# Cross-attention value transposes and PSUM bank plan, a Vector/GpSimd re-split of the residual update with its semaphore counts, and a new tap schedule for the long convolution

A Trainium2 kernel in raw Bass, reviewed for correctness before it was run.

## The reference

~~~python
import math
import jax, jax.numpy as jnp
from jax import lax
import numpy as np
D_MODEL = 1024
BATCH = 1
SEQ = 512
DEPTH = 2
CHUNK = 64
MEM_LEN = 256
N_MIXERS = 4
GROUP_W = D_MODEL // N_MIXERS
POOL_GROUPS = 4
POOL_CH = GROUP_W // POOL_GROUPS
POOL_WINDOWS = (2, 4, 8, 16)
SCONV_W = 3
DIFF_HEADS = 4
DIFF_DV = GROUP_W // DIFF_HEADS
DIFF_DK = DIFF_DV // 2
ROT_DIMS = DIFF_DK // 4
ROPE_THETA = 500000.0
CONF_W = 31
X_HEADS = 4
X_HD = D_MODEL // X_HEADS
D_FF = ((8 * D_MODEL // 3 + 127) // 128) * 128
Q_BLOCK = 128
EPS = 1e-6
POOL_COLS = GROUP_W
SCONV_COLS = 3 * GROUP_W
DIFF_COLS = 3 * GROUP_W
CONF_COLS = 2 * GROUP_W
IN_COLS = POOL_COLS + SCONV_COLS + DIFF_COLS + CONF_COLS
SPLITS = [POOL_COLS, POOL_COLS + SCONV_COLS, POOL_COLS + SCONV_COLS + DIFF_COLS]
kernel_name = "hybrid_parallel_group_streaming_encoder"
def rms_norm(x, g):
    x32 = x.astype(jnp.float32)
    y = x32 * lax.rsqrt(jnp.mean(x32 * x32, axis=-1, keepdims=True) + EPS)
    return (y * g.astype(jnp.float32)).astype(x.dtype)
def layer_norm(x, g, b):
    x32 = x.astype(jnp.float32)
    mu = jnp.mean(x32, axis=-1, keepdims=True)
    xc = x32 - mu
    y = xc * lax.rsqrt(jnp.mean(xc * xc, axis=-1, keepdims=True) + EPS)
    return (y * g.astype(jnp.float32) + b.astype(jnp.float32)).astype(x.dtype)
def swiglu(h, w_gate, w_up, w_down):
    return (jax.nn.silu(h @ w_gate) * (h @ w_up)) @ w_down
def causal_depthwise_conv(u, w):
    k = w.shape[0]
    return lax.conv_general_dilated(
        u, w[:, None, :].astype(u.dtype), window_strides=(1,), padding=[(k - 1, 0)],
        dimension_numbers=("NWC", "WIO", "NWC"), feature_group_count=u.shape[-1])
def pool_mixer(u, pool_w, pool_scale):
    b, s, _ = u.shape
    ug = u.reshape(b, s, POOL_GROUPS, POOL_CH)
    u32 = ug.astype(jnp.float32)
    cs = jnp.cumsum(u32, axis=1)
    t = jnp.arange(s)
    means = []
    for g, w in enumerate(POOL_WINDOWS):
        c = cs[:, :, g]
        lo = jnp.pad(c, ((0, 0), (w, 0), (0, 0)))[:, :s]
        cnt = jnp.minimum(t + 1, w).astype(jnp.float32)
        means.append((c - lo) / cnt[None, :, None])
    mixed = (jnp.stack(means, axis=2) - u32).astype(u.dtype)
    y = jnp.einsum("bsgc,gcd->bsgd", mixed, pool_w)
    return y.reshape(b, s, GROUP_W) * pool_scale
def partial_rope(x, cos, sin):
    half = ROT_DIMS // 2
    xr = x[..., :ROT_DIMS].astype(jnp.float32)
    x1, x2 = xr[..., :half], xr[..., half:]
    c = cos[:, :, None, None, :]
    s = sin[:, :, None, None, :]
    rot = jnp.concatenate([x1 * c - x2 * s, x2 * c + x1 * s], axis=-1)
    return jnp.concatenate([rot.astype(x.dtype), x[..., ROT_DIMS:]], axis=-1)
def diff_attention(q, k, v, lam):
    b, s = q.shape[:2]
    nb = s // Q_BLOCK
    qb = jnp.moveaxis(q.reshape(b, nb, Q_BLOCK, DIFF_HEADS, 2, DIFF_DK), 1, 0)
    kpos = jnp.arange(s)
    scale = DIFF_DK ** -0.5
    def block(args):
        qblk, i = args
        sc = jnp.einsum("bqhcd,bkhcd->bchqk", qblk, k).astype(jnp.float32) * scale
        qpos = i * Q_BLOCK + jnp.arange(Q_BLOCK)
        limit = (qpos // CHUNK + 1) * CHUNK
        mask = kpos[None, :] < limit[:, None]
        sc = jnp.where(mask, sc, -jnp.inf)
        p = jax.nn.softmax(sc, axis=-1)
        a = p[:, 0] - lam * p[:, 1]
        return jnp.einsum("bhqk,bkhd->bqhd", a.astype(v.dtype), v)
    o = lax.map(block, (qb, jnp.arange(nb)))
    return jnp.moveaxis(o, 0, 1).reshape(b, s, DIFF_HEADS, DIFF_DV)
def setup_inputs(seed: int = 0) -> dict:
    key = jax.random.key(seed)
    ks = iter(jax.random.split(key, 64))
    def nrm(shape, scale):
        return scale * jax.random.normal(next(ks), shape, jnp.float32)
    def gain(shape):
        return 1.0 + nrm(shape, 0.02)
    L, D, F, G = DEPTH, D_MODEL, D_FF, GROUP_W
    return {
        "x": nrm((BATCH, SEQ, D), 1.0),
        "mem": nrm((BATCH, MEM_LEN, D), 1.0),
        "positions": jnp.broadcast_to(jnp.arange(SEQ, dtype=jnp.int32), (BATCH, SEQ)),
        "f1_pre_g": gain((L, D)),
        "f1_w_gate": nrm((L, D, F), D ** -0.5),
        "f1_w_up": nrm((L, D, F), D ** -0.5),
        "f1_w_down": nrm((L, F, D), F ** -0.5),
        "f1_post_g": gain((L, D)),
        "mix_pre_g": gain((L, D)),
        "w_in": nrm((L, D, IN_COLS), D ** -0.5),
        "pool_w": nrm((L, POOL_GROUPS, POOL_CH, POOL_CH), POOL_CH ** -0.5),
        "pool_scale": gain((L, G)),
        "sconv_w": nrm((L, SCONV_W, G), SCONV_W ** -0.5),
        "lam_q1": nrm((L, DIFF_DK), 0.1),
        "lam_k1": nrm((L, DIFF_DK), 0.1),
        "lam_q2": nrm((L, DIFF_DK), 0.1),
        "lam_k2": nrm((L, DIFF_DK), 0.1),
        "diff_subln_g": gain((L, DIFF_DV)),
        "conf_dw_w": nrm((L, CONF_W, G), CONF_W ** -0.5),
        "conf_dw_b": nrm((L, G), 0.02),
        "conf_ln_g": gain((L, G)),
        "conf_ln_b": nrm((L, G), 0.02),
        "w_o": nrm((L, D, D), D ** -0.5),
        "mix_post_g": gain((L, D)),
        "x_pre_g": gain((L, D)),
        "x_mem_g": gain((L, D)),
        "x_wq": nrm((L, D, D), D ** -0.5),
        "x_wk": nrm((L, D, D), D ** -0.5),
        "x_wv": nrm((L, D, D), D ** -0.5),
        "x_wo": nrm((L, D, D), D ** -0.5),
        "x_post_g": gain((L, D)),
        "f2_pre_g": gain((L, D)),
        "f2_w_gate": nrm((L, D, F), D ** -0.5),
        "f2_w_up": nrm((L, D, F), D ** -0.5),
        "f2_w_down": nrm((L, F, D), F ** -0.5),
        "f2_post_g": gain((L, D)),
    }
def reference(x, mem, positions,
              f1_pre_g, f1_w_gate, f1_w_up, f1_w_down, f1_post_g,
              mix_pre_g, w_in, pool_w, pool_scale, sconv_w,
              lam_q1, lam_k1, lam_q2, lam_k2, diff_subln_g,
              conf_dw_w, conf_dw_b, conf_ln_g, conf_ln_b, w_o, mix_post_g,
              x_pre_g, x_mem_g, x_wq, x_wk, x_wv, x_wo, x_post_g,
              f2_pre_g, f2_w_gate, f2_w_up, f2_w_down, f2_post_g):
    b, s, d = x.shape
    m_len = mem.shape[1]
    inv_freq = ROPE_THETA ** (-jnp.arange(0, ROT_DIMS, 2, dtype=jnp.float32) / ROT_DIMS)
    ang = positions.astype(jnp.float32)[..., None] * inv_freq
    cos, sin = jnp.cos(ang), jnp.sin(ang)
    for l in range(DEPTH):
        h = rms_norm(x, f1_pre_g[l])
        x = x + 0.5 * rms_norm(swiglu(h, f1_w_gate[l], f1_w_up[l], f1_w_down[l]), f1_post_g[l])
        h = rms_norm(x, mix_pre_g[l])
        z = h @ w_in[l]
        za, zb, zc, zd = jnp.split(z, SPLITS, axis=-1)
        ya = pool_mixer(za, pool_w[l], pool_scale[l])
        xs, bg, cg = jnp.split(zb, 3, axis=-1)
        yb = bg * causal_depthwise_conv(cg * xs, sconv_w[l])
        zq, zk, zv = jnp.split(zc, 3, axis=-1)
        q = partial_rope(zq.reshape(b, s, DIFF_HEADS, 2, DIFF_DK), cos, sin)
        k = partial_rope(zk.reshape(b, s, DIFF_HEADS, 2, DIFF_DK), cos, sin)
        v = zv.reshape(b, s, DIFF_HEADS, DIFF_DV)
        lambda_init = 0.8 - 0.6 * math.exp(-0.3 * l)
        lam = (jnp.exp(jnp.sum(lam_q1[l].astype(jnp.float32) * lam_k1[l].astype(jnp.float32)))
               - jnp.exp(jnp.sum(lam_q2[l].astype(jnp.float32) * lam_k2[l].astype(jnp.float32)))
               + lambda_init)
        o = diff_attention(q, k, v, lam)
        yc = (rms_norm(o, diff_subln_g[l]) * (1.0 - lambda_init)).reshape(b, s, GROUP_W)
        ga, gg = jnp.split(zd, 2, axis=-1)
        u = ga * jax.nn.sigmoid(gg)
        u = causal_depthwise_conv(u, conf_dw_w[l]) + conf_dw_b[l]
        yd = jax.nn.silu(layer_norm(u, conf_ln_g[l], conf_ln_b[l]))
        y = jnp.concatenate([ya, yb, yc, yd], axis=-1) @ w_o[l]
        x = x + rms_norm(y, mix_post_g[l])
        h = rms_norm(x, x_pre_g[l])
        mn = rms_norm(mem, x_mem_g[l])
        qx = (h @ x_wq[l]).reshape(b, s, X_HEADS, X_HD)
        kx = (mn @ x_wk[l]).reshape(b, m_len, X_HEADS, X_HD)
        vx = (mn @ x_wv[l]).reshape(b, m_len, X_HEADS, X_HD)
        sc = jnp.einsum("bshd,bmhd->bhsm", qx, kx).astype(jnp.float32) * (X_HD ** -0.5)
        p = jax.nn.softmax(sc, axis=-1)
        ox = jnp.einsum("bhsm,bmhd->bshd", p.astype(vx.dtype), vx).reshape(b, s, d) @ x_wo[l]
        x = x + rms_norm(ox, x_post_g[l])
        h = rms_norm(x, f2_pre_g[l])
        x = x + 0.5 * rms_norm(swiglu(h, f2_w_gate[l], f2_w_up[l], f2_w_down[l]), f2_post_g[l])
    return x
_drawn_inputs = setup_inputs
def setup_inputs(seed=0):
    import zlib
    import numpy as np
    out = dict(_drawn_inputs(seed))
    spreads = {}
    factors = {'f1_pre_g': 2.69,
     'f1_post_g': 3.856,
     'pool_scale': 5.801,
     'lam_q2': 3.022,
     'diff_subln_g': 6.017,
     'conf_dw_b': 3.923,
     'conf_ln_g': 7.132,
     'conf_ln_b': 8.0,
     'mix_post_g': 3.094,
     'x_pre_g': 3.68,
     'x_post_g': 3.664,
     'f2_pre_g': 5.297,
     'f2_post_g': 22.463}
    for name, (base, spread) in spreads.items():
        noise = np.random.default_rng([zlib.crc32(name.encode()), seed]).standard_normal(out[name].shape)
        drawn = base * np.exp(spread * noise) if base else spread * noise
        out[name] = __import__('jax').numpy.asarray(drawn.astype(out[name].dtype))
    for name, factor in factors.items():
        out[name] = (out[name] * factor).astype(out[name].dtype)
    return out
~~~

## The kernel before

This version passed the check below.

Parts that the change does not touch are left out, as marked.

~~~python
import math
from contextlib import ExitStack
import numpy as np
import concourse.bass as bass
from concourse import mybir
F32, F32R, I32 = mybir.dt.float32, mybir.dt.float32r, mybir.dt.int32
ALU, ACT, AX = mybir.AluOpType, mybir.ActivationFunctionType, mybir.AxisListType
P, D, SEQ, DEPTH, MEM, FF = 128, 1024, 512, 2, 256, 2816
KD, KF, KFH = D // P, FF // P, FF // P // 2
EPS = 1e-6
POOL_WINDOWS = (2, 4, 8, 16)
SCW, CFW = 3, 31
DIFF_DK, DIFF_DV, DIFF_H, X_H, X_HD, CHUNK = 32, 64, 4, 4, 256, 64
ROT, THETA = DIFF_DK // 4, 500000.0
QB = SEQ // P
SIZES = (("f1gu", 2 * KF), ("f1dn", 2 * KD), ("kx", KD), ("win", 18), ("wo", KD), ("vx", KD),
         ("qx", KD), ("xo", KD), ("f2gu", 2 * KF), ("f2dn", 2 * KD))
BASE, NB = {}, 0
for _n, _k in SIZES:
    BASE[_n] = NB
    NB += _k
DT, NDT = {}, 0
# ... lines 23 to 26 left out
NAT = 2 * KD
RING = 2
WARM_UP = 6
PAR, NPAR = {}, 0
# ... lines 31 to 35 left out
    NPAR += _k
C_ID, C_FREQ, C_SIGN, C_INVW, C_EDGE, C_ROW = 0, 128, 129, 130, 132, 164
NCONST = C_ROW + 128 + CHUNK
NTH, NSQ = {"PRE1": 1, "MEM": 2, "PRE2": 3, "LN": 4, "PRE3": 5, "PRE4": 6}, 6
(S_PRE1, S_MEM, S_POST1, S_PRE2, S_LN, S_POST2, S_PRE3, S_POST3, S_PRE4, S_POST4), NSTAT = range(10), 10
MIX_ORDER = (2, 3, 6, 7, 0, 1, 4, 5)
H_PRE1, H_PRE2, H_MIX, H_PRE3, H_OX, H_PRE4, NH = 0, 8, 16, 22, 30, 38, 46
POST = {"f1dn": (S_POST1, 0), "wo": (S_POST2, 1), "xo": (S_POST3, 2), "f2dn": (S_POST4, 3)}
NY = KD - 1
XD = {S_PRE2: 0, S_PRE3: 4, S_PRE4: 8, S_PRE1: 11}
NXD, NXP, X0 = 14, 2, 3
NUNIT = QB * DIFF_H
DIFF_SCALE, X_SCALE = DIFF_DK ** -0.5, X_HD ** -0.5
def build(nc, x_d, mem_d, pos_d, w8_d, wd_d, par_d, poolw_d, lam_d, const_d, out_d):
    ctx = ExitStack()
    with ctx:
        place = [(nc.sbuf_base + 63) // 64 * 64]
        def at(name, shape, dt, where=None):
            n = int(np.prod(shape[1:])) * 4
            off = place[0] if where is None else where
# ... lines 56 to 118 left out
        PAD = POOL_WINDOWS[-1]
# ... lines 120 to 148 left out
        ps = ctx.enter_context(nc.psum_tensor("ps", [P, 8, 512], F32))
        B_STAT, B_BC = 6, 7
        O_BANK = [0] * (QB - 1) + [6]
        def sem(name):
            return ctx.enter_context(nc.semaphore(name))
# ... lines 154 to 182 left out
        def _(sp):
            sp.dma_start(par_all[:, 0:DEPTH, :], par_d).then_inc(consts_in, 16)
            sp.dma_start(const[:], const_d).then_inc(consts_in, 16)
            sp.dma_start(lam_in[:], lam_d.to_broadcast([P, DEPTH * 4 * DIFF_DK])
                         .rearrange("p (l a k) -> p l a k", l=DEPTH, a=4)).then_inc(consts_in, 16)
            sp.dma_start(x[:, 0:KD // 2, :], x_d[:, 0:KD // 2, :]).then_inc(x_in[0], 16)
            with sp.Fori(0, DEPTH) as l:
                def load(p, s, kc, src):
                    sp.wait_ge(w_lo_done, 2 * p + s + 1)
                    sp.dma_start(w_in_f32[:, s, 0:kc, :], src.rearrange("p (k m) -> p k m", k=kc))\
                        .then_inc(w_loaded[s], 16)
# ... lines 194 to 200 left out
                for s in range(2):
                    load(l * (NB // 2) + BASE["f1dn"] // 2, s, KFH,
                         wd_d[bass.ds(l * 4 * KD + s, 1), :, :].rearrange("a p n -> (a p) n"))
                sp.wait_ge(w_used, l * NB + 2 * KF + RING)
                sp.dma_start(mem_f32[:], mem_d).then_inc(mem_in, 16)
                sp.dma_start(pos_i[:], pos_d.to_broadcast([P, SEQ])).then_inc(pos_in, 16)
                loads(BASE["f1dn"] + 2, 2 * KD - 2, KFH, wd_d, 2)
                loads(BASE["kx"], KD, KD, w8_d, 2 * KF)
                sp.wait_ge(stat_sum, l * NSTAT + S_POST1 + 1)
                sp.dma_start(poolw[:], poolw_d[bass.ds(l, 1), :, :, :].rearrange("a p t n -> (a p) t n"))\
                    .then_inc(poolw_in, 16)
                loads(BASE["win"], BASE["f2dn"] - BASE["win"], KD, w8_d, 2 * KF + KD)
                loads(BASE["f2dn"], 2 * KD, KFH, wd_d, 2 * KD)
            for i in (0, 1, 3, 2):
                if i == KD // 2 - 1:
                    sp.wait_ge(x_ready_p, DEPTH * NXP + 1)
                else:
                    sp.wait_ge(x_ready, (DEPTH - 1) * NXD + XD[S_PRE1] + X0 + i + 1)
                sp.dma_start(out_d[:, 2 * i:2 * i + 2, :], x[:, 2 * i:2 * i + 2, :]).then_inc(stored, 16)
            sp.wait_ge(stored, 16 * (KD // 2))
        @block.tensor
        def _(pe):
            pe.sem_inc(w_used, RING)
            pe.wait_ge(setup_p, 1)
            for _ in range(WARM_UP):
                pe.matmul(ps[:, 5, :], ones[:, :], ones[:].rearrange("p (o n) -> p o n", o=1)
                          .to_broadcast([P, SEQ // P, P]), start=True, stop=True)
            with pe.Fori(0, DEPTH) as l:
                def product(bank, width, p, kcs, rhs, first, last, chunk=None, order=None, at_chunk=None):
                    s = p[1]
                    n_k = kcs[1] - kcs[0]
                    pe.wait_ge(w_hi_done, 2 * p[0] + s + 1)
                    for i, k in enumerate(order or range(n_k)):
                        if chunk is not None:
                            pe.wait_ge(h_lo_done, chunk + k + 1)
                        if at_chunk is not None:
                            at_chunk(k)
# ... lines 238 to 241 left out
                    for k in range(n_k):
                        mm = pe.matmul(ps[:, bank, 0:width], w_lo[:, s, k, :], rhs(kcs[0] + k)[0],
                                       start=False, stop=(last and k == n_k - 1))
                    mm.then_inc(w_used, 1)
                def keep_warm(n):
                    for _ in range(n):
                        pe.matmul(ps[:, 5, :], ones[:, :], ones[:].rearrange("p (o n) -> p o n", o=1)
                                  .to_broadcast([P, SEQ // P, P]), start=True, stop=True)
                def project(name, n_tiles, rhs, inputs, width=SEQ, inputs_kf=None, chunk=None, after=(None, None),
                            order=None, at_chunk=None):
                    by_act = name in ("kx", "vx")
                    peel = after != (None, None) or at_chunk is not None
                    def tile(j, s, chunk=None, bank=None):
# ... lines 255 to 257 left out
                        elif by_act:
                            pe.wait_ge(act_tiles, l * NAT + (KD if name == "vx" else 0) + 2 * j + s + 1)
                        else:
                            pe.wait_ge(dve_tiles, l * NDT + DT[name] + 2 * j + s + 1)
# ... lines 262 to 329 left out
                def scores(n):
# ... lines 331 to 338 left out
                    for c in range(2):
# ... lines 340 to 345 left out
                        mm = pe.matmul(ps[:, bank, keys - CHUNK:keys], mask[r:r + 1, 0:P],
                                       mask[r:r + 1, P:P + CHUNK], start=False, stop=True)
                    mm.then_inc(a_s, 1)
                def mix_transpose(n):
                    pe.wait_ge(a_mix, l * NUNIT + n + 1)
                    if n >= 1:
                        pe.wait_ge(a_trc, l * NUNIT + n)
                    for k in range(n // DIFF_H + 1):
                        mm = pe.transpose(ps[:, 6, k * P:(k + 1) * P], amix[:, n % 2, k * P:(k + 1) * P], ident)
                    mm.then_inc(a_tr, 1)
                def values(n):
                    qb, h = n // DIFF_H, n % DIFF_H
# ... lines 358 to 362 left out
                    for k in range(qb + 1):
                        mm = pe.matmul(ps[:, (7, 1)[qb % 2], h * DIFF_DV:(h + 1) * DIFF_DV],
                                       amix_t[:, n % 2, k * P:(k + 1) * P], v[:, k, h * DIFF_DV:(h + 1) * DIFF_DV],
                                       start=(k == 0), stop=(k == qb))
                    mm.then_inc(a_pv, 1)
                def out_transpose(qb):
                    pe.wait_ge(o_out, l * QB + qb + 1)
                    if 1 <= qb < QB - 1:
                        pe.wait_ge(yc_lo, l * QB + qb)
                    for t in range(2):
                        mm = pe.transpose(ps[:, O_BANK[qb], t * P:(t + 1) * P], oc[:, t * P:(t + 1) * P], ident)
                    mm.then_inc(o_tr, 1)
                for t in range(NUNIT + 3):
                    if t < NUNIT:
# ... lines 377 to 395 left out
                def mixed_chunk(k):
                    if k == MIX_ORDER[2]:
                        out_transpose(QB - 1)
                    if k in MIX_ORDER[:6]:
                        pe.wait_ge(h_lo_done, l * NH + H_MIX + MIX_ORDER.index(k) + 1)
                    else:
                        pe.wait_ge(yc_lo, l * QB + QB)
                project("wo", KD, h_rhs, [(yc_lo, l * QB + QB - 1)], order=MIX_ORDER, at_chunk=mixed_chunk)
                project("vx", KD, mem_rhs, [left_bank_0("wo")], width=MEM,
                        after=(lambda: y_sums("wo"), lambda: spread(S_POST2)))
                project("qx", KD, h_rhs, [(act_tiles, l * NAT + 2 * KD - 1 + RING)], chunk=l * NH + H_PRE3,
                        after=(lambda: pe.wait_ge(act_tiles, l * NAT + 2 * KD + RING), lambda: x_sums(S_PRE3, "PRE3"), lambda: spread(S_PRE3), None))
                for n in range(4):
                    if n >= 2:
                        pe.wait_ge(vx_tok, l * 4 + n - 1)
                    for f in range(4):
                        mm = pe.transpose(ps[:, 2 + n % 2, f * P:(f + 1) * P],
                                          vxt[:, 4 * (n % 2) + f, (n // 2) * P:(n // 2 + 1) * P], ident)
                    mm.then_inc(vx_tr, 1)
                pe.wait_ge(dve_tiles, l * NDT + DT["qx"] + KD + RING)
                pe.wait_ge(vx_tok, l * 4 + 4)
                pe.wait_ge(r_ready, l * NSTAT + S_PRE3 + 1)
                for t in range(QB + 2):
                    if t < QB:
                        if t >= 2:
                            pe.wait_ge(x_exp, l * QB + t - 1)
                        for h in range(X_H):
                            for c in range(2):
                                mm = pe.matmul(ps[:, 2 + 2 * (t % 2) + h // 2, (h % 2) * MEM:(h % 2 + 1) * MEM],
                                               qx[:, 2 * h + c, t * P:(t + 1) * P], kx[:, 2 * h + c, :],
                                               start=(c == 0), stop=(c == 1))
                        mm.then_inc(x_s, 1)
                    if t >= 2:
                        pe.wait_ge(x_nrm, l * QB + t - 1)
                        if t >= 3:
                            pe.wait_ge(x_trc, l * QB + t - 2)
                        for mc in range(2):
                            for h in range(X_H):
                                mm = pe.transpose(ps[:, 6 + mc, h * P:(h + 1) * P],
                                                  px[:, t % 2, h, mc * P:(mc + 1) * P], ident)
                        mm.then_inc(x_tr, 1)
                pe.wait_ge(x_trc, l * QB + QB)
                for n in range(2 * X_H):
                    if n >= 2:
                        pe.wait_ge(h_lo_done, l * NH + H_OX + n - 1)
                    for mc in range(2):
                        mm = pe.matmul(ps[:, n % 2, :], vx[:, mc, n * P:(n + 1) * P], pxt[:, mc, n // 2, :],
                                       start=(mc == 0), stop=(mc == 1))
                    mm.then_inc(x_pv, 1)
                project("xo", KD, h_rhs, [(h_lo_done, l * NH + H_OX + KD)])
                keep_warm(2)
                y_sums("xo")
                keep_warm(3)
                spread(S_POST3)
                keep_warm(5)
                project("f2gu", 2 * KF, h_rhs, [], chunk=l * NH + H_PRE4,
                        after=(None, lambda: x_sums(S_PRE4, "PRE4"), lambda: spread(S_PRE4), None))
                project("f2dn", KD, hid_rhs, [], inputs_kf=l * 2 * KF + KF)
                keep_warm(2)
# ... lines 455 to 459 left out
        def _(act):
# ... lines 461 to 463 left out
            act.wait_ge(lam_arg, 1)
            act.activation(lam_s[:], lam_s[:], ACT.Exp).then_inc(lam_exp, 1)
            with act.Fori(0, DEPTH) as l:
                LB = l * (NB // 2)
                def prep(p, s, kc):
                    act.wait_ge(w_loaded[s], (LB + p + 1) * 16)
                    act.wait_ge(w_used, 2 * (LB + p) + s + 1)
                    act.activation(w_hi[:, s, 0:kc, :], w_in_f32[:, s, 0:kc, :], ACT.Copy).then_inc(w_hi_done, 1)
                def x_hi(no, gain, m):
                    if no in (S_PRE1, S_PRE4) and m >= KD - 2:
                        act.wait_ge(x_ready_p, l * NXP + (1 if no == S_PRE1 else 2))
                    else:
                        act.wait_ge(x_ready, l * NXD + (XD[no] if no != S_PRE1 else XD[no] - NXD) + X0 + m // 2 + 1)
                    act.activation(h_hi[:, m, :], x[:, m, :], ACT.Copy, scale=g(gain, m)).then_inc(h_hi_done, 1)
                def x_squares(n=KD):
                    act.activation(sqx[:, 0:n, :], x[:, 0:n, :], ACT.Square).then_inc(sq_ready, 1)
                def take_r(no, dst, width=SEQ, bank=B_BC):
                    act.wait_ge(stat_bc, l * NSTAT + no + 1)
                    act.activation(dst[:], ps[:, bank, 0:width], ACT.Copy).then_inc(r_ready, 1)
                def y_square(name, m, s):
                    act.wait_ge(dve_tiles, l * NDT + DT[name] + m + 1 + RING)
                    act.wait_ge(ysq_used, (l * 4 + POST[name][1]) * NY + m - 1 + RING)
                    act.activation(epi[:, s, :], ps[:, s, :], ACT.Square).then_inc(ysq_ready, 1)
                def ffn(n, no):
                    base = BASE[f"f{n}gu"] // 2
                    fi = l * 2 * KF + (n - 1) * KF
                    def pair(j, kc, first=False, second=False):
# ... lines 491 to 501 left out
                        act.wait_ge(prod_done, fi + j + 1)
                        act.activation(hid_hi[:, bass.ds(j, 1), :], epi[:, 1, :], ACT.Copy).then_inc(hid_hi_done, 1)
                    pair(0, KD, first=True)
                    pair(1, KD, second=True)
# ... lines 506 to 526 left out
                def out_project(name):
                    with act.Fori(0, KD // 2) as j:
                        for s in range(2):
                            prep(BASE[name] // 2 + j + 1, s, KD)
                            y_square(name, 2 * j + s, s)
                def memory_project(name, dst, post, no, gain):
                    hi_after = {2: (0, 1), 3: (2, 3), 4: (4, 5), 5: (6, 7)}
                    for m in range(KD):
                        prep(BASE[name] // 2 + m // 2 + 1, m % 2, KD)
                        act.activation(dst[:, m, :], ps[:, m % 2, 0:MEM], ACT.Copy).then_inc(act_tiles, 1)
                        if m == 1:
                            take_r(post, r_post)
# ... lines 539 to 559 left out
                for j in range(9):
# ... lines 561 to 567 left out
                    if j == 7:
                        act.wait_ge(qk_ready, l * 4 + 4)
                        act.activation(qk_hi[:, 0:2, :], qk[:, 0:2, :], ACT.Copy, scale=DIFF_SCALE)
                        act.activation(qk_hi[:, 2:4, :], qk[:, 2:4, :], ACT.Copy).then_inc(qk_hi_done, 1)
                for t in range(2):
                    act.wait_ge(v_tr, l * 2 + t + 1)
                    act.activation(v[:, :, t * P:(t + 1) * P],
                                   ps[:, 4 + t, :].rearrange("p (c n) -> p c n", c=QB), ACT.Copy).then_inc(v_tok, 1)
                for t in range(NUNIT + 6):
                    if t < NUNIT:
# ... lines 578 to 586 left out
                    if 2 <= t <= NUNIT + 1:
# ... lines 588 to 590 left out
                        if n >= 2:
                            act.wait_ge(a_pv, l * NUNIT + n - 1)
                        act.activation(amix_t[:, n % 2, 0:keys], ps[:, 6, 0:keys], ACT.Copy).then_inc(a_trc, 1)
                    if t >= 7 and (t - 7) % 4 == 0:
                        qb = (t - 7) // 4
# ... lines 596 to 614 left out
                    if t == 6:
                        take_r(S_LN, r_post, bank=1)
                        act.wait_ge(yb_ready, l + 1)
                        for i in range(2):
                            act.activation(h_hi[:, 2 + i, :], bg[:, i, :], ACT.Copy).then_inc(h_hi_done, 1)
                    if t == NUNIT + 3:
                        act.wait_ge(ln_ready, l + 1)
                        for i in range(2):
                            act.activation(u[:, i, :], u[:, i, :], ACT.Silu, bias=g("ln_b", i)).then_inc(yd_ready, 1)
                        for i in range(2):
                            act.wait_ge(yd_ready, l * 2 + i + 1)
                            act.activation(h_hi[:, 6 + i, :], u[:, i, :], ACT.Copy).then_inc(h_hi_done, 1)
                        for i in range(2):
                            act.wait_ge(pool_y, l * 2 + i + 1)
                            act.activation(h_hi[:, i, :], ps[:, 2 + i, :], ACT.Copy, scale=g("pool_scale", i)).then_inc(h_hi_done, 1)
                out_project("wo")
                memory_project("vx", vxt, S_POST2, S_PRE3, "x_pre_g")
                for j in range(KD // 2):
                    prep(BASE["qx"] // 2 + j + 1, 0, KD)
                    if j == 1:
                        take_r(S_PRE3, r_pre)
                    prep(BASE["qx"] // 2 + j + 1, 1, KD)
                for n in range(4):
                    act.wait_ge(vx_tr, l * 4 + n + 1)
                    act.activation(vx[:, n // 2, (n % 2) * SEQ:(n % 2 + 1) * SEQ], ps[:, 2 + n % 2, :], ACT.Copy)\
                        .then_inc(vx_tok, 1)
                for t in range(QB + 2):
                    if t < QB:
                        act.wait_ge(x_max, l * QB + t + 1)
                        if t >= 2:
                            act.wait_ge(x_tr, l * QB + t - 1)
                        for h in range(X_H):
                            e = act.activation(px[:, t % 2, h, :],
                                               ps[:, 2 + 2 * (t % 2) + h // 2, (h % 2) * MEM:(h % 2 + 1) * MEM], ACT.Exp,
                                               bias=att_s[:, t % 2, 0, h:h + 1],
                                               accum_out=att_s[:, t % 2, 1, h:h + 1])
                        e.then_inc(x_exp, 1)
                    if t >= 2:
                        act.wait_ge(x_tr, l * QB + t - 1)
                        for mc in range(2):
                            e = act.activation(pxt[:, mc, :, (t - 2) * P:(t - 1) * P],
                                               ps[:, 6 + mc, :].rearrange("p (h n) -> p h n", h=X_H), ACT.Copy)
                        e.then_inc(x_trc, 1)
                for n in range(2 * X_H):
                    act.wait_ge(x_pv, l * 2 * X_H + n + 1)
                    act.activation(h_hi[:, n, :], ps[:, n % 2, :], ACT.Copy).then_inc(h_hi_done, 1)
                out_project("xo")
                take_r(S_POST3, r_post)
                for m in range(KD):
                    x_hi(S_PRE4, "f2_pre_g", m)
                x_squares(KD - 2)
                ffn(2, S_PRE4)
                ffn_out(2, [])
                take_r(S_POST4, r_post)
        @block.gpsimd
        def _(pool):
# ... lines 671 to 676 left out
            with pool.Fori(0, DEPTH) as l:
                LB = l * (NB // 2)
# ... lines 679 to 688 left out
                def ffn(n):
# ... lines 690 to 696 left out
                    base = BASE[name] // 2
                    def out_pair(j, kc, first=False, last=False):
                        for s in range(2):
                            if kc or s == 0:
# ... lines 701 to 708 left out
                def out_project(name):
                    def pair(j, first=False, last=False):
                        for s in range(2):
                            prep(BASE[name] // 2 + j + 1, s, KD)
                            if not (first and s == 0 or last and s == 1):
                                add_square(name, 2 * j + s, s)
                    pair(0, first=True)
                    with pool.Fori(1, KD // 2 - 1) as j:
                        pair(j)
                    pair(KD // 2 - 1, last=True)
                def update_x(no, y):
                    pool.wait_ge(r_ready, l * NSTAT + no + 1)
                    last = y[:, KD - 2:KD, :]
                    pool.tensor_tensor(last, last, r_post[:].rearrange("p (o n) -> p o n", o=1)
                                       .to_broadcast([P, 2, SEQ]), ALU.mult)
                    pool.drain()
                    pool.tensor_tensor(x[:, KD - 2:KD, :], x[:, KD - 2:KD, :], last, ALU.add).then_inc(x_ready_p, 1)
                    pool.drain()
                def x_squares():
                    last = x[:, KD - 2:KD, :]
                    pool.tensor_tensor(sqx[:, KD - 2:KD, :], last, last, ALU.mult).then_inc(sq_ready_p, 1)
                prep(0, 0, KD)
                prep(0, 1, KD)
                pool.wait_ge(x_ready_p, l * NXP + 1)
                x_squares()
                ffn(1)
                for m in range(KD):
                    prep(BASE["kx"] // 2 + m // 2 + 1, m % 2, KD)
                pool.memset(za[:, :, 0:PAD], 0.0)
                pool.memset(zb[:, :, 0:PAD], 0.0)
                pool.memset(zc[:, :, 0:PAD], 0.0)
                pool.memset(cpad[:, :, 0:SCW - 1], 0.0)
                pool.memset(upad[:, :, 0:CFW - 1], 0.0)
# ... lines 742 to 786 left out
        def _(dve):
# ... lines 788 to 821 left out
                stt(neg_lam[:, l:l + 1], lam_s[:, 2 * l + 1:2 * l + 2], -(0.8 - 0.6 * math.exp(-0.3 * l)),
                    lam_s[:, 2 * l:2 * l + 1], ALU.add, ALU.subtract)
            dve.drain()
            dve.tensor_copy(mask[:], const[:, C_ROW:C_ROW + P + CHUNK])
            dve.tensor_copy(par_all[:, DEPTH, :], par_all[:, 0, :])
            dve.tensor_copy(par[:], par_all[:, 0, :])
            dve.drain()
            dve.sem_inc(par_ready, 1)
            dve.wait_ge(x_in[0], 16)
            dve.sem_inc(x_ready, KD // 4)
            dve.wait_ge(x_in[1], 16)
            dve.sem_inc(x_ready, X0 - KD // 4)
            dve.sem_inc(x_ready_p, 1)
            with dve.Fori(0, DEPTH) as l:
                def lo_of(m_dst, in0, gain=None):
                    hi = h_hi[:, m_dst, :].bitcast(F32)
                    if gain is None:
                        dve.tensor_tensor(h_lo[:, m_dst, :], in0, hi, ALU.subtract).then_inc(h_lo_done, 1)
                    else:
                        stt(h_lo[:, m_dst, :], in0, gain, hi, ALU.mult, ALU.subtract).then_inc(h_lo_done, 1)
                def factors(no, width, count, bank=B_STAT):
                    n = width // P
                    dve.wait_ge(stat_sum, l * NSTAT + no + 1)
                    rsqrt(ps[:, bank, 0:n], n, count)
                    dve.tensor_tensor(diag[:, 0:n, :], ident.rearrange("p (o n) -> p o n", o=1).to_broadcast([P, n, P]),
                                      stat[:, 1, 0:n].rearrange("p (n o) -> p n o", o=1).to_broadcast([P, n, P]),
                                      ALU.mult).then_inc(stat_diag, 1)
                def x_lo(first_h, gain, m):
                    dve.wait_ge(h_hi_done, l * NH + first_h + m + 1)
                    lo_of(m, x[:, m, :], g(gain, m))
                def add_squares(name, sq):
# ... lines 853 to 862 left out
                def pre_norm(name, first_h, gain):
# ... lines 864 to 866 left out
                    factors({"PRE1": S_PRE1, "PRE2": S_PRE2, "PRE3": S_PRE3}[name], SEQ, D)
                def update_x(y, i):
                    c = slice(2 * i, 2 * i + 2)
                    dve.tensor_tensor(y[:, c, :], y[:, c, :], r_post[:].rearrange("p (o n) -> p o n", o=1)
                                      .to_broadcast([P, 2, SEQ]), ALU.mult)
                    dve.drain()
                    dve.tensor_tensor(x[:, c, :], x[:, c, :], y[:, c, :], ALU.add).then_inc(x_ready, 1)
                def post_norm(name, y, pairs=KD // 2):
                    no, nth = POST[name]
                    dve.wait_ge(ysq_ready, (l * 4 + nth) * KD + KD + RING)
                    dve.wait_ge(ysq_used, (l * 4 + nth) * NY + NY + RING)
                    dve.tensor_tensor(acc[:], acc[:], epi[:, 1, :], ALU.add).then_inc(y_summed, 1)
                    factors(no, SEQ, D)
                    if name == "f2dn":
                        dve.tensor_copy(par[:], par_all[:, bass.ds(l + 1, 1), :])
                        dve.drain()
                        dve.sem_inc(par_ready, 1)
                    dve.wait_ge(r_ready, l * NSTAT + no + 1)
                    for i in range(pairs):
                        update_x(y, i)
# ... lines 887 to 890 left out
                def ffn_in(n):
                    tile0 = l * NB + BASE[f"f{n}gu"]
                    fi = l * 2 * KF + (n - 1) * KF
                    def pair(j, bank=0):
                        dve.wait_ge(r_ready, l * NSTAT + (S_PRE1, S_PRE4)[n - 1] + 1)
                        dve.wait_ge(w_used, tile0 + 2 * j + 1 + RING)
                        dve.tensor_tensor(epi[:, 0, :], ps[:, bank, :], r_pre[:], ALU.mult).then_inc(dve_tiles, 1)
# ... lines 898 to 975 left out
                pre_norm("PRE2", H_PRE2, "mix_pre_g")
                dve.wait_ge(pads_done, l + 1)
                dve.wait_ge(r_ready, l * NSTAT + S_PRE2 + 1)
                dests = ([ga[:, t, :] for t in range(2)] + [gg[:, t, :] for t in range(2)] + [qk[:, t, :] for t in range(4)]
                         + [vt[:, t, :] for t in range(2)] + [xs[:, t, :] for t in range(2)]
                         + [cg[:, t, :] for t in range(2)] + [bg[:, t, :] for t in range(2)]
                         + [za[:, t, PAD:PAD + SEQ] for t in range(2)])
                half = ROT // 2
                swap = [i + half if i < half else i - half if i < ROT else i for i in range(32)]
                per_tile = -(-(CFW - 1) // 13)
                done_taps = 0
                for i in range(18):
                    dve.wait_ge(w_used, l * NB + BASE["win"] + i + 1 + RING)
                    dve.tensor_tensor(dests[i], ps[:, i if i < 4 else i % 2, :], r_pre[:], ALU.mult).then_inc(dve_tiles, 1)
                    if i == 4:
                        dve.wait_ge(tanh_done, l + 1)
                        stt(upad[:, :, CFW - 1:], gg[:], 1.0, ga[:], ALU.add, ALU.mult)
                        dve.drain()
                        for t in range(2):
                            dve.tensor_scalar(u[:, t, :], upad[:, t, CFW - 1:CFW - 1 + SEQ], g("conf_w", 2 * (CFW - 1) + t),
                                              g("conf_b", t), ALU.mult, ALU.add)
                        dve.drain()
                    if i == 7:
                        dve.drain()
                        for r in range(4):
                            dve.stream_shuffle(rope[:, r, :], qk[:, r, :], swap).then_inc(rope_shuf, 1)
                    if i >= 5:
                        n = min(per_tile, CFW - 1 - done_taps)
                        if n > 0:
                            for tap in range(done_taps, done_taps + n):
                                for t in range(2):
                                    stt(u[:, t, :], upad[:, t, tap:tap + SEQ], g("conf_w", 2 * tap + t), u[:, t, :],
                                        ALU.mult, ALU.add)
                                dve.drain()
                            done_taps += n
                            if done_taps == CFW - 1:
                                dve.sem_inc(u_ready, 1)
                    if i == 16:
                        dve.wait_ge(qk_hi_done, l + 1)
                        stt(qk_lo[:, 0:2, :], qk[:, 0:2, :], DIFF_SCALE, qk_hi[:, 0:2, :].bitcast(F32), ALU.mult, ALU.subtract)
                        dve.tensor_tensor(qk_lo[:, 2:4, :], qk[:, 2:4, :], qk_hi[:, 2:4, :].bitcast(F32),
                                          ALU.subtract).then_inc(qk_lo_done, 1)
                    if i == 13:
                        for r in range(4):
                            dve.wait_ge(rope_mul, l * 4 + r + 1)
                            dve.tensor_tensor(qk[:, r, :], qk[:, r, :], rope[:, r, :], ALU.add).then_inc(qk_ready, 1)
                assert done_taps == CFW - 1
                def short_conv(k_):
# ... lines 1024 to 1042 left out
                for t in range(NUNIT + 6):
# ... lines 1044 to 1049 left out
                    if 1 <= t <= NUNIT:
# ... lines 1051 to 1061 left out
                        stt(amix[:, n % 2, 0:keys], prob[:, n % 2, 1, 0:keys], r[:, 1:2], amix[:, n % 2, 0:keys],
                            ALU.mult, ALU.add).then_inc(a_mix, 1)
                    if t >= 8 and (t - 8) % 4 == 0:
                        qb = (t - 8) // 4
# ... lines 1066 to 1069 left out
                        dve.tensor_tensor(oc[:].rearrange("p (h n) -> p h n", h=DIFF_H),
                                          ps[:, (7, 1)[qb % 2], 0:2 * P].rearrange("p (h n) -> p h n", h=DIFF_H),
                                          stat[:, 1, 0:DIFF_H].rearrange("p (h o) -> p h o", o=1)
                                          .to_broadcast([P, DIFF_H, DIFF_DV]), ALU.mult).then_inc(o_out, 1)
                    if t >= 9 and (t - 9) % 4 == 0:
                        qb = (t - 9) // 4
# ... lines 1076 to 1086 left out
                    if t == 4:
                        dve.wait_ge(sq_ready, l * NSQ + NTH["LN"])
                        dve.tensor_tensor(epi[:, 0, :], epi[:, 0, :], epi[:, 1, :], ALU.add).then_inc(sq_summed, 1)
                    if t == 5:
                        factors(S_LN, SEQ, 2 * P, bank=0)
# ... lines 1092 to 1096 left out
                    if t == 9:
                        for i in range(2):
                            dve.wait_ge(h_hi_done, l * NH + H_MIX + i + 1)
                            lo_of(2 + i, bg[:, i, :])
                    if t in (10, 13):
                        pooled((10, 13).index(t))
                    if t == NUNIT + 4:
                        for i in range(2):
                            dve.wait_ge(h_hi_done, l * NH + H_MIX + 2 + i + 1)
                            lo_of(6 + i, u[:, i, :])
                        for i in range(2):
                            dve.wait_ge(h_hi_done, l * NH + H_MIX + 4 + i + 1)
                            lo_of(i, ps[:, 2 + i, :], g("pool_scale", i))
                out_project("wo", "mix_post_g")
                post_norm("wo", y_r)
                pre_norm("PRE3", H_PRE3, "x_pre_g")
                for m in range(KD):
                    dve.wait_ge(r_ready, l * NSTAT + S_PRE3 + 1)
                    dve.wait_ge(w_used, l * NB + BASE["qx"] + m + 1 + RING)
                    stt(qx[:, m, :], ps[:, m if m < 4 else m % 2, :], X_SCALE, r_pre[:], ALU.mult, ALU.mult).then_inc(dve_tiles, 1)
                dve.drain()
                for t in range(QB + 1):
# ... lines 1119 to 1125 left out
                        n = t - 1
                        dve.wait_ge(x_exp, l * QB + n + 1)
                        dve.reciprocal(att_s[:, n % 2, 2, :], att_s[:, n % 2, 1, :])
                        dve.drain()
                        for h in range(X_H):
                            e = dve.tensor_scalar(px[:, n % 2, h, :], px[:, n % 2, h, :], att_s[:, n % 2, 2, h:h + 1], None, ALU.mult)
                        e.then_inc(x_nrm, 1)
                for n in range(2 * X_H):
                    dve.wait_ge(h_hi_done, l * NH + H_OX + n + 1)
                    lo_of(n, ps[:, n % 2, :])
                dve.drain()
                out_project("xo", "x_post_g")
                post_norm("xo", y_r, 2)
                for m in range(KD):
                    x_lo(H_PRE4, "f2_pre_g", m)
                    if m == 1:
                        update_x(y_r, 2)
                add_squares("PRE4", sqx)
                factors(S_PRE4, SEQ, D)
                ffn_in(2)
                with dve.Fori(0, KD // 2) as j:
                    for s in range(2):
                        take_y("f2dn", j, s, "f2_post_g", y, True)
                dve.drain()
                post_norm("f2dn", y, KD // 2 - 1)
def _blocks(w, kc):
    L, K, N = w.shape
    w = w.reshape(L, K // (kc * P), kc, P, N // P, P)
    return w.transpose(0, 4, 1, 3, 2, 5).reshape(L, -1, P, kc * P)
def _columns(a):
    a = np.asarray(a)
    L = a.shape[0]
    return a.reshape(L, -1, P).transpose(2, 0, 1)
def _constants():
# ... lines 1160 to 1175 left out
def kernel(**a):
# ... lines 1177 to 1180 left out
    G = 2 * P
# ... lines 1182 to 1188 left out
    par = np.concatenate([_columns(a[n]) for n in ("f1_pre_g", "f1_post_g", "mix_pre_g", "mix_post_g", "x_pre_g", "x_mem_g",
                                                   "x_post_g", "f2_pre_g", "f2_post_g", "pool_scale", "sconv_w")]
                         + [np.tile(a["diff_subln_g"], (1, 2)).T.reshape(P, DEPTH, 1)]
# ... lines 1192 to 1206 left out
    aps = [nc.dram_tensor(k, v.shape, mybir.dt.from_np(v.dtype), kind="ExternalInput").ap() for k, v in ins.items()]
    out = nc.dram_tensor("out", (P, KD, SEQ), F32, kind="ExternalOutput").ap()
# ... lines 1209 to 1212 left out
~~~

## The change

The change takes work off the critical path of each layer. The transposes of the cross-attention values move from before the scores to the tail of the attention loop, in banks 0 and 1. The value products rotate over banks 2 to 5, so `xo` can start on each chunk of its input as soon as that chunk is ready. GpSimd now updates the upper half of `x` after `xo` and `f2dn`, with `x_ready` and `x_ready_p` renumbered to match, and the 30 remaining convolution taps are spread over tiles 4 to 15 around the rope steps.

~~~diff
--- before.py
+++ after.py
@@ -41,10 +41,10 @@
 MIX_ORDER = (2, 3, 6, 7, 0, 1, 4, 5)
 H_PRE1, H_PRE2, H_MIX, H_PRE3, H_OX, H_PRE4, NH = 0, 8, 16, 22, 30, 38, 46
 POST = {"f1dn": (S_POST1, 0), "wo": (S_POST2, 1), "xo": (S_POST3, 2), "f2dn": (S_POST4, 3)}
 NY = KD - 1
-XD = {S_PRE2: 0, S_PRE3: 4, S_PRE4: 8, S_PRE1: 11}
-NXD, NXP, X0 = 14, 2, 3
+XD = {S_PRE2: 0, S_PRE3: 4, S_PRE4: 8, S_PRE1: 10}
+NXD, NXP, X0 = 12, 4, 2
 NUNIT = QB * DIFF_H
 DIFF_SCALE, X_SCALE = DIFF_DK ** -0.5, X_HD ** -0.5
 def build(nc, x_d, mem_d, pos_d, w8_d, wd_d, par_d, poolw_d, lam_d, const_d, out_d):
     ctx = ExitStack()
@@ -210,11 +210,11 @@
                 sp.dma_start(poolw[:], poolw_d[bass.ds(l, 1), :, :, :].rearrange("a p t n -> (a p) t n"))\
                     .then_inc(poolw_in, 16)
                 loads(BASE["win"], BASE["f2dn"] - BASE["win"], KD, w8_d, 2 * KF + KD)
                 loads(BASE["f2dn"], 2 * KD, KFH, wd_d, 2 * KD)
-            for i in (0, 1, 3, 2):
-                if i == KD // 2 - 1:
-                    sp.wait_ge(x_ready_p, DEPTH * NXP + 1)
+            for i in range(KD // 2):
+                if i >= 2:
+                    sp.wait_ge(x_ready_p, DEPTH * NXP + i - 1)
                 else:
                     sp.wait_ge(x_ready, (DEPTH - 1) * NXD + XD[S_PRE1] + X0 + i + 1)
                 sp.dma_start(out_d[:, 2 * i:2 * i + 2, :], x[:, 2 * i:2 * i + 2, :]).then_inc(stored, 16)
             sp.wait_ge(stored, 16 * (KD // 2))
@@ -404,17 +404,16 @@
                 project("vx", KD, mem_rhs, [left_bank_0("wo")], width=MEM,
                         after=(lambda: y_sums("wo"), lambda: spread(S_POST2)))
                 project("qx", KD, h_rhs, [(act_tiles, l * NAT + 2 * KD - 1 + RING)], chunk=l * NH + H_PRE3,
                         after=(lambda: pe.wait_ge(act_tiles, l * NAT + 2 * KD + RING), lambda: x_sums(S_PRE3, "PRE3"), lambda: spread(S_PRE3), None))
-                for n in range(4):
+                def vx_transpose(n):
                     if n >= 2:
                         pe.wait_ge(vx_tok, l * 4 + n - 1)
                     for f in range(4):
-                        mm = pe.transpose(ps[:, 2 + n % 2, f * P:(f + 1) * P],
+                        mm = pe.transpose(ps[:, n % 2, f * P:(f + 1) * P],
                                           vxt[:, 4 * (n % 2) + f, (n // 2) * P:(n // 2 + 1) * P], ident)
                     mm.then_inc(vx_tr, 1)
                 pe.wait_ge(dve_tiles, l * NDT + DT["qx"] + KD + RING)
-                pe.wait_ge(vx_tok, l * 4 + 4)
                 pe.wait_ge(r_ready, l * NSTAT + S_PRE3 + 1)
                 for t in range(QB + 2):
                     if t < QB:
                         if t >= 2:
@@ -424,8 +423,11 @@
                                 mm = pe.matmul(ps[:, 2 + 2 * (t % 2) + h // 2, (h % 2) * MEM:(h % 2 + 1) * MEM],
                                                qx[:, 2 * h + c, t * P:(t + 1) * P], kx[:, 2 * h + c, :],
                                                start=(c == 0), stop=(c == 1))
                         mm.then_inc(x_s, 1)
+                    if t >= QB:
+                        vx_transpose(2 * (t - QB))
+                        vx_transpose(2 * (t - QB) + 1)
                     if t >= 2:
                         pe.wait_ge(x_nrm, l * QB + t - 1)
                         if t >= 3:
                             pe.wait_ge(x_trc, l * QB + t - 2)
@@ -434,16 +436,17 @@
                                 mm = pe.transpose(ps[:, 6 + mc, h * P:(h + 1) * P],
                                                   px[:, t % 2, h, mc * P:(mc + 1) * P], ident)
                         mm.then_inc(x_tr, 1)
                 pe.wait_ge(x_trc, l * QB + QB)
+                pe.wait_ge(vx_tok, l * 4 + 4)
                 for n in range(2 * X_H):
-                    if n >= 2:
-                        pe.wait_ge(h_lo_done, l * NH + H_OX + n - 1)
+                    if n >= 4:
+                        pe.wait_ge(h_lo_done, l * NH + H_OX + n - 3)
                     for mc in range(2):
-                        mm = pe.matmul(ps[:, n % 2, :], vx[:, mc, n * P:(n + 1) * P], pxt[:, mc, n // 2, :],
+                        mm = pe.matmul(ps[:, 2 + n % 4, :], vx[:, mc, n * P:(n + 1) * P], pxt[:, mc, n // 2, :],
                                        start=(mc == 0), stop=(mc == 1))
                     mm.then_inc(x_pv, 1)
-                project("xo", KD, h_rhs, [(h_lo_done, l * NH + H_OX + KD)])
+                project("xo", KD, h_rhs, [], at_chunk=lambda k: pe.wait_ge(h_lo_done, l * NH + H_OX + k + 1))
                 keep_warm(2)
                 y_sums("xo")
                 keep_warm(3)
                 spread(S_POST3)
@@ -469,10 +472,10 @@
                     act.wait_ge(w_loaded[s], (LB + p + 1) * 16)
                     act.wait_ge(w_used, 2 * (LB + p) + s + 1)
                     act.activation(w_hi[:, s, 0:kc, :], w_in_f32[:, s, 0:kc, :], ACT.Copy).then_inc(w_hi_done, 1)
                 def x_hi(no, gain, m):
-                    if no in (S_PRE1, S_PRE4) and m >= KD - 2:
-                        act.wait_ge(x_ready_p, l * NXP + (1 if no == S_PRE1 else 2))
+                    if no in (S_PRE1, S_PRE4) and m >= KD // 2:
+                        act.wait_ge(x_ready_p, l * NXP + (0 if no == S_PRE1 else 2) + m // 2 - 1)
                     else:
                         act.wait_ge(x_ready, l * NXD + (XD[no] if no != S_PRE1 else XD[no] - NXD) + X0 + m // 2 + 1)
                     act.activation(h_hi[:, m, :], x[:, m, :], ACT.Copy, scale=g(gain, m)).then_inc(h_hi_done, 1)
                 def x_squares(n=KD):
@@ -633,12 +636,8 @@
                     prep(BASE["qx"] // 2 + j + 1, 0, KD)
                     if j == 1:
                         take_r(S_PRE3, r_pre)
                     prep(BASE["qx"] // 2 + j + 1, 1, KD)
-                for n in range(4):
-                    act.wait_ge(vx_tr, l * 4 + n + 1)
-                    act.activation(vx[:, n // 2, (n % 2) * SEQ:(n % 2 + 1) * SEQ], ps[:, 2 + n % 2, :], ACT.Copy)\
-                        .then_inc(vx_tok, 1)
                 for t in range(QB + 2):
                     if t < QB:
                         act.wait_ge(x_max, l * QB + t + 1)
                         if t >= 2:
@@ -648,17 +647,22 @@
                                                ps[:, 2 + 2 * (t % 2) + h // 2, (h % 2) * MEM:(h % 2 + 1) * MEM], ACT.Exp,
                                                bias=att_s[:, t % 2, 0, h:h + 1],
                                                accum_out=att_s[:, t % 2, 1, h:h + 1])
                         e.then_inc(x_exp, 1)
+                    if t >= QB:
+                        for n in (2 * (t - QB), 2 * (t - QB) + 1):
+                            act.wait_ge(vx_tr, l * 4 + n + 1)
+                            act.activation(vx[:, n // 2, (n % 2) * SEQ:(n % 2 + 1) * SEQ], ps[:, n % 2, :], ACT.Copy)\
+                                .then_inc(vx_tok, 1)
                     if t >= 2:
                         act.wait_ge(x_tr, l * QB + t - 1)
                         for mc in range(2):
                             e = act.activation(pxt[:, mc, :, (t - 2) * P:(t - 1) * P],
                                                ps[:, 6 + mc, :].rearrange("p (h n) -> p h n", h=X_H), ACT.Copy)
                         e.then_inc(x_trc, 1)
                 for n in range(2 * X_H):
                     act.wait_ge(x_pv, l * 2 * X_H + n + 1)
-                    act.activation(h_hi[:, n, :], ps[:, n % 2, :], ACT.Copy).then_inc(h_hi_done, 1)
+                    act.activation(h_hi[:, n, :], ps[:, 2 + n % 4, :], ACT.Copy).then_inc(h_hi_done, 1)
                 out_project("xo")
                 take_r(S_POST3, r_post)
                 for m in range(KD):
                     x_hi(S_PRE4, "f2_pre_g", m)
@@ -717,20 +721,21 @@
                         pair(j)
                     pair(KD // 2 - 1, last=True)
                 def update_x(no, y):
                     pool.wait_ge(r_ready, l * NSTAT + no + 1)
-                    last = y[:, KD - 2:KD, :]
-                    pool.tensor_tensor(last, last, r_post[:].rearrange("p (o n) -> p o n", o=1)
-                                       .to_broadcast([P, 2, SEQ]), ALU.mult)
-                    pool.drain()
-                    pool.tensor_tensor(x[:, KD - 2:KD, :], x[:, KD - 2:KD, :], last, ALU.add).then_inc(x_ready_p, 1)
+                    for i in (2, 3):
+                        c = slice(2 * i, 2 * i + 2)
+                        pool.tensor_tensor(y[:, c, :], y[:, c, :], r_post[:].rearrange("p (o n) -> p o n", o=1)
+                                           .to_broadcast([P, 2, SEQ]), ALU.mult)
+                        pool.drain()
+                        pool.tensor_tensor(x[:, c, :], x[:, c, :], y[:, c, :], ALU.add).then_inc(x_ready_p, 1)
                     pool.drain()
                 def x_squares():
                     last = x[:, KD - 2:KD, :]
                     pool.tensor_tensor(sqx[:, KD - 2:KD, :], last, last, ALU.mult).then_inc(sq_ready_p, 1)
                 prep(0, 0, KD)
                 prep(0, 1, KD)
-                pool.wait_ge(x_ready_p, l * NXP + 1)
+                pool.wait_ge(x_ready_p, l * NXP + 2)
                 x_squares()
                 ffn(1)
                 for m in range(KD):
                     prep(BASE["kx"] // 2 + m // 2 + 1, m % 2, KD)
@@ -827,12 +832,11 @@
             dve.tensor_copy(par[:], par_all[:, 0, :])
             dve.drain()
             dve.sem_inc(par_ready, 1)
             dve.wait_ge(x_in[0], 16)
-            dve.sem_inc(x_ready, KD // 4)
+            dve.sem_inc(x_ready, X0)
             dve.wait_ge(x_in[1], 16)
-            dve.sem_inc(x_ready, X0 - KD // 4)
-            dve.sem_inc(x_ready_p, 1)
+            dve.sem_inc(x_ready_p, X0)
             with dve.Fori(0, DEPTH) as l:
                 def lo_of(m_dst, in0, gain=None):
                     hi = h_hi[:, m_dst, :].bitcast(F32)
                     if gain is None:
@@ -981,9 +985,9 @@
                          + [cg[:, t, :] for t in range(2)] + [bg[:, t, :] for t in range(2)]
                          + [za[:, t, PAD:PAD + SEQ] for t in range(2)])
                 half = ROT // 2
                 swap = [i + half if i < half else i - half if i < ROT else i for i in range(32)]
-                per_tile = -(-(CFW - 1) // 13)
+                taps_after = {4: 1, 5: 3, 6: 3, 7: 1, 8: 3, 9: 3, 10: 3, 11: 3, 12: 3, 13: 1, 14: 3, 15: 3}
                 done_taps = 0
                 for i in range(18):
                     dve.wait_ge(w_used, l * NB + BASE["win"] + i + 1 + RING)
                     dve.tensor_tensor(dests[i], ps[:, i if i < 4 else i % 2, :], r_pre[:], ALU.mult).then_inc(dve_tiles, 1)
@@ -998,19 +1002,17 @@
                     if i == 7:
                         dve.drain()
                         for r in range(4):
                             dve.stream_shuffle(rope[:, r, :], qk[:, r, :], swap).then_inc(rope_shuf, 1)
-                    if i >= 5:
-                        n = min(per_tile, CFW - 1 - done_taps)
-                        if n > 0:
-                            for tap in range(done_taps, done_taps + n):
-                                for t in range(2):
-                                    stt(u[:, t, :], upad[:, t, tap:tap + SEQ], g("conf_w", 2 * tap + t), u[:, t, :],
-                                        ALU.mult, ALU.add)
-                                dve.drain()
-                            done_taps += n
-                            if done_taps == CFW - 1:
-                                dve.sem_inc(u_ready, 1)
+                    n = taps_after.get(i, 0)
+                    for tap in range(done_taps, done_taps + n):
+                        for t in range(2):
+                            stt(u[:, t, :], upad[:, t, tap:tap + SEQ], g("conf_w", 2 * tap + t), u[:, t, :],
+                                ALU.mult, ALU.add)
+                        dve.drain()
+                    done_taps += n
+                    if n and done_taps == CFW - 1:
+                        dve.sem_inc(u_ready, 1)
                     if i == 16:
                         dve.wait_ge(qk_hi_done, l + 1)
                         stt(qk_lo[:, 0:2, :], qk[:, 0:2, :], DIFF_SCALE, qk_hi[:, 0:2, :].bitcast(F32), ALU.mult, ALU.subtract)
                         dve.tensor_tensor(qk_lo[:, 2:4, :], qk[:, 2:4, :], qk_hi[:, 2:4, :].bitcast(F32),
@@ -1131,24 +1133,22 @@
                             e = dve.tensor_scalar(px[:, n % 2, h, :], px[:, n % 2, h, :], att_s[:, n % 2, 2, h:h + 1], None, ALU.mult)
                         e.then_inc(x_nrm, 1)
                 for n in range(2 * X_H):
                     dve.wait_ge(h_hi_done, l * NH + H_OX + n + 1)
-                    lo_of(n, ps[:, n % 2, :])
+                    lo_of(n, ps[:, 2 + n % 4, :])
                 dve.drain()
                 out_project("xo", "x_post_g")
                 post_norm("xo", y_r, 2)
                 for m in range(KD):
                     x_lo(H_PRE4, "f2_pre_g", m)
-                    if m == 1:
-                        update_x(y_r, 2)
                 add_squares("PRE4", sqx)
                 factors(S_PRE4, SEQ, D)
                 ffn_in(2)
                 with dve.Fori(0, KD // 2) as j:
                     for s in range(2):
                         take_y("f2dn", j, s, "f2_post_g", y, True)
                 dve.drain()
-                post_norm("f2dn", y, KD // 2 - 1)
+                post_norm("f2dn", y, 2)
 def _blocks(w, kc):
     L, K, N = w.shape
     w = w.reshape(L, K // (kc * P), kc, P, N // P, P)
     return w.transpose(0, 4, 1, 3, 2, 5).reshape(L, -1, P, kc * P)
~~~

## The check

The check is the build for the chip, then a run in the instruction-level simulator with its race detector on. The run must end, and the outputs must be finite and agree with the reference within bounds. The ways it can end:

A. it passes
B. a data race: two accesses to the same memory (SBUF, PSUM or DRAM) that nothing orders, a PSUM bank conflict among them
C. a semaphore race: a wait that different increments can meet, or an increment or clear that is not ordered with a wait and can change what the wait sees
D. deadlock or hang: instructions wait on each other for ever, whether the build finds the cycle, the simulator stops, or the run times out
E. NaN or inf turns up in an output or on the way
F. wrong values: finite, but they differ from the reference by more than the check allows
G. a read of memory that was never written or still holds another tile's data, or an access out of bounds
H. the build refuses the kernel: no space, an operand or instruction that the hardware rules do not allow, or a check of the builder such as low-precision accumulation
I. the chip stops the program with an error

## The review, before the run

**`x_ready`.** The Vector engine increments it 4 (f1dn) + 4 (wo) + 2 (xo) + 2 (f2dn) = 12 times a layer, which is `NXD`.
- The start value is `X0` = 2, and the offsets 0, 4, 8, 10 match the order of the updates.
- PRE1 in layer 1 waits for 12+10-12+2+1 = 13, the first f2dn pair of layer 0 (2+10+1).
- The store waits for 25 and 26; the total is 2+24 = 26.

**`x_ready_p`.** It starts at 2 after `x_in[1]`, then gains two per GpSimd `update_x`, so four a layer.
- PRE1 waits for 4l+1 and 4l+2; PRE4 waits for 4l+3 and 4l+4.
- GpSimd's own wait is 4l+2. The store waits for 9 and 10, and the total is 10.
- The Vector increment of 2 is ordered before every GpSimd increment by `pool.wait_ge(x_ready_p, l * NXP + 2)`.

**`x[:, 4:6]` and `y[:, 4:6]`, now on GpSimd.**
- The multiply and the add are separated by `pool.drain()`, and the other pair is disjoint.
- Inputs are ordered by `pool.wait_ge(r_ready, ...)`, which follows `y_summed` and hence all `take_y` writes.
- Vector `x_lo` reads x only after `h_hi_done`, and ScalarE produces that only after `x_ready_p`.
- `r_post` is next written by ScalarE after it has waited for both pairs. If `y` shares bytes with `h_hi` or `h_lo` at the same index, each chunk is still consumed before it is overwritten.

**Banks 0 and 1 for the value transposes.**
- The qx tiles there are drained by `dve_tiles ... + KD + RING`, and `vxt` is complete by the `act_tiles` wait in qx's `after`.
- Transposes 2 and 3 wait for `vx_tok` 4l+1 and 4l+2, the copies of the same bank.
- `xo` writes bank 0 only after `vx_tok` 4l+4.

**Deadlock in the attention loop.**
- TensorE at t=4 issues transposes 0 and 1 before waiting on `x_nrm`. ScalarE at t=4 copies them, then waits for `x_tr`.
- At t=5 TensorE needs `vx_tok` 4l+2 and `x_trc` three; ScalarE gave both at t=4. No cycle.

**Banks 2 to 5 for the value products.**
- Their last users are the scores of t=2 (banks 2, 3) and t=3 (banks 4, 5).
- TensorE has waited for `x_nrm` 4, which follows every exponential and maximum.
- Reuse at n=4 waits for `H_OX + 1`, which is chunk 0 in bank 2; n=7 waits for chunk 3 in bank 5.
- ScalarE and Vector both read `2 + n % 4`, one after the other through `h_hi_done`.
- `keep_warm` writes bank 5 after `xo`, whose first tile has waited for chunk 7.

**`xo` with `at_chunk`.** `peel` becomes true, as it is for `wo`. The hook must run on the first tile only, since in `wo` it contains `out_transpose(QB - 1)`. The wait `H_OX + k + 1` covers `h_lo[k]` and, through it, `h_hi[k]`. Later tiles follow in TensorE order. y stays in banks 0 and 1.

**Taps.** 1+3+3+1+3·5+1+3+3 = 30 = `CFW - 1`. The tap at i=4 follows the initialisation and its drain. `u_ready` fires once, at i=15, because of `if n and`. Its visible neighbours do not need it earlier: tile 15 uses weight pair 7, and `qk_ready` still comes at i=13. Tap order, and so rounding, is the same.

**Numerics, shapes.** The transpose mapping from `vxt` to `vx` is unchanged; only the bank differs. Each value product fills one bank.

**Least trusted place.** `vxt` used to die before the first score. It now lives to t=5, while ScalarE writes `px` from t=0 and `pxt` from t=2. The address plan (`at(..., where=...)`) is not shown. If `px` or `pxt` sits on `vxt`, this becomes a race or wrong values. A size estimate says the cross-attention buffers (`qx` 16 KiB, `pxt` 16, `y_r` 16, mem 16, `vxt`, `vx`, `px` 8 each) come to 88 KiB. The hidden-layer arrays take about 88 KiB as well, so no overlap of `vxt` is forced. The second unseen point is who waits for `u_ready`, now one tile later.

Chances: A 0.80, B 0.07, C 0.02, D 0.03, E 0.01, F 0.04, G 0.01, H 0.01, I 0.01.

Forecast: A

## The result

The version passed the check.

## Which parts matter

Each of these was run through the same check:

- the change without its part at lines 438 to 640 (from `for n in range(2 * X_H):`) of the kernel before: deadlocked ("DeadlockException: Deadlock detected! / simulate(): machine quiescent with 13 timeline(s) still parked — deadlock: /   core 0 I-3208: parked on SemWait { wait: SyncWait { sync_type: semaphore, id: 119, ant_name: Some("x_ready"), wait_mode: sem_ge_reg, wait_value: None, wait_reg: Some("Activation_tmp_3205") }, receive_overhead_ns: 8 }")
- the change without its part at lines 652 to 725 (from `if t >= 2:`) of the kernel before: deadlocked ("DeadlockException: Deadlock detected! / simulate(): machine quiescent with 25 timeline(s) still parked — deadlock: /   core 0 I-2511: parked on DeviceAcquire { device: Engine { engine: PE, component: WAIT_STAGE }, role: OTHER, parts: DeviceParts { mask: 65535, mode: 0 } }")

## Why

**`x_ready`.** Vector adds 4 (f1dn), 4 (wo), 2 (xo) and 2 (f2dn) a layer, which is the 12 in `NXD, NXP, X0 = 12, 4, 2`. It starts at 2. The first layer's PRE1 may therefore ask `x_ready` only for m below 4; `m >= KD // 2` sends the rest to `x_ready_p`.

The first ablation decides this place. Putting lines 438 to 640 back restores the test `m >= KD - 2` beside the new constants. PRE1 at m = 4 in layer 0 then asks for 0 + 10 - 12 + 2 + 2 + 1 = 3, but only 2 exists.

- Code order: ScalarE's `x_hi` for PRE1 comes before Vector's f1dn `update_x`, the next source of an increment.
- ScalarE waits for that update, and the update lies behind the feed-forward that needs PRE1.

The tool names `x_ready` with an Activation register. It does not name the trip, and the PRE1 call is in lines left out. In layer 0, PRE2 and PRE3 ask for at most 6 and 10, which arrive. PRE4 comes after ScalarE's restored `vx_tr` loop. That loop would stop ScalarE on another semaphore, since TensorE waits for `x_exp` at t = 2, before its first value transpose at t = 4. PRE1 is what remains.

**`x_ready_p`.** It starts at 2, and GpSimd's `for i in (2, 3):` adds two per `update_x`, four a layer. PRE4 asks for 4l+3 and 4l+4, the next PRE1 for 4l+5 and 4l+6, and the stores for 9 and 10 of 10.

**Value transposes.** At t = 4 TensorE transposes 0 and 1 without a `vx_tok` wait, and ScalarE copies them before its `x_tr` wait. At t = 5 transposes 2 and 3 need `vx_tok` 4l+1 and 4l+2, which ScalarE gives at its t = 4 without waiting for anything TensorE does at t = 5.

The second ablation puts lines 652 to 725 back.

- If the copies inserted just before line 652 belong to that part, nothing raises `vx_tok`. In code order TensorE's `vx_tok` wait at t = 5 precedes its last `px` transposes, and ScalarE's wait for those is its next stop. TensorE waits for a copy that no engine makes, and ScalarE waits for TensorE.
- The same part also restores a one-increment `update_x`. PRE4 at m = 6 in layer 0 would then wait for 4 while only 3 exists.

The message names only TensorE's wait stage, so it does not separate the two.

**Banks 2 to 5.** The last scores there (t = 2 and 3) have been read, because TensorE has passed `x_nrm` 4. Reuse at n waits for `H_OX + n - 3`, the Vector read of chunk n - 4 in the same bank. ScalarE and Vector both read `2 + n % 4`. Leaving either on `n % 2` would read banks 0 and 1, which hold value transposes and, in bank 0, soon the first `xo` product (not run alone).

**Early start of `xo`.** The wait `H_OX + k + 1` for each chunk is enough because the value products left bank 0, which the first `xo` tile fills (`y_square` reads the tiles in banks 0 and 1); the later tiles follow the wait for the last chunk. `vx_tok` 4l+4 covers the last copies out of those banks. With products still in 0 and 1, `xo` would overwrite chunks not yet split (not run).

**Taps.** `taps_after` sums to 30 = `CFW - 1`. The tap at i = 4 follows the initial value of `u` and its drain. `if n and` lets `u_ready` fire once.

**Not settled.** `vxt` now lives through the attention loop beside `px` and `pxt`, and the address plan is left out; only the pass speaks for it. Each ablation removed several edits together, so neither shows that a single edit is needed. No run isolates the taps, the store order or the Vector side of the re-split.

## On a chip

Nothing shown ran on a chip. The PSUM skill page says two engines in one bank and quadrant at once raise an error rather than wait, so the new use of banks 0 to 5 rests on the semaphores holding under the chip's own timing. Whether the re-split is faster is also open: the SBUF page says a GpSimd instruction that reads SBUF and a Vector instruction with two SBUF inputs contend for the shared port.

## The review in hindsight

The forecast was right. The deciding step was the layer-by-layer sum of increments for both x semaphores, set against the waits of PRE1, PRE4 (for `x_ready_p`), GpSimd and the stores. The first ablation stops on `x_ready`, where that sum says the old test would ask for 3 of 2. The second decisive step was tracing t = 4 and t = 5: "TensorE needs `vx_tok` 4l+2 and `x_trc` three; ScalarE gave both at t=4." The second ablation fits that place, though its message names no semaphore.

One step is weak. The size estimate offered for the longer life of `vxt` does not name `kx`, which the scores read in the same loop. It also shows at most that the buffers could fit, not where they lie. The review did say the address plan was not shown, and kept chances for a race and wrong values there.

The review also treated the chunk waits of `xo` and the move of the products to banks 2 to 5 in separate paragraphs. It did not say that the first is safe because of the second.

## What to carry to other kernels

When work moves from one engine to another, recount both engines' semaphores together: start value, increments per layer, and every wait and branch that chooses between them. In the first ablation, by count, the new constants beside the old branch ask for a third increment when two exist, and the run stopped on that semaphore. When a producer moves inside a loop, move its consumer on the other engine with it, and walk both programs trip by trip in code order: the second ablation, which by its position takes out the consumer's copies, deadlocked, though its message does not say on which wait.
